# A change to a kernel

A Trainium2 kernel in raw Bass. Each change is traced through the code before it is run; then its result is given, and at the end why.

## The inputs

From the reference program:

~~~python
D_MODEL = 1024
BATCH = 1
SEQ = 256
DEPTH = 1
D_MIX = D_MODEL
RWKV_WIDTH = D_MIX // 2
RWKV_HEAD_DIM = 64
RWKV_HEADS = RWKV_WIDTH // RWKV_HEAD_DIM
DECAY_LORA = 64
ICLR_LORA = 64
GATE_LORA = 128
GLA_V_WIDTH = D_MIX - RWKV_WIDTH
GLA_HEADS = 4
GLA_DV = GLA_V_WIDTH // GLA_HEADS
GLA_DK = GLA_DV // 2
GLA_K_WIDTH = GLA_HEADS * GLA_DK
GLA_GATE_LORA = 16
GLA_TAU = 16.0
GLA_CHUNK = 16
N_GROUPS = 4
EXPERTS_PER_GROUP = 8
N_EXPERTS = N_GROUPS * EXPERTS_PER_GROUP
TOP_K = 2
D_EXPERT = 512
MOE_BLOCK = 128
RMS_EPS = 1e-6
RWKV_GN_EPS = 64e-5
RWKV_SPLITS = (RWKV_WIDTH, RWKV_WIDTH, RWKV_WIDTH, DECAY_LORA, DECAY_LORA, ICLR_LORA, ICLR_LORA, GATE_LORA)
GLA_SPLITS = (GLA_K_WIDTH, GLA_K_WIDTH, GLA_V_WIDTH, GLA_GATE_LORA, GLA_GATE_LORA, GLA_V_WIDTH)
RWKV_COLS = sum(RWKV_SPLITS)
D_IN_PROJ = RWKV_COLS + sum(GLA_SPLITS)
DEPTH_2 = 2
N_EVEN = (DEPTH_2 + 1) // 2
N_ODD = DEPTH_2 // 2
Q_BLOCK = 128
EPS = 1e-6
SB_HEADS = 8
SB_HEAD_DIM = 64
MLA_HEADS = 8
def setup_inputs(seed=0):
    out = dict(first_inputs(seed))
    for name, value in second_inputs(seed + 1).items():
        if name != "x":
            out[name + "_2"] = value
    return out
def setup_inputs(seed=0):
    import zlib
    import numpy as np
    out = dict(_drawn_inputs(seed))
    spreads = {}
    factors = {'rw_ln_b': 4.122,
     'moe_b_coarse': 3.5,
     'moe_b_fine': 3.016,
     'att_q_latent_norm_2': 5.425,
     'att_kv_latent_norm_2': 3.754,
     'att_q_norm_2': 3.385,
     'att_k_norm_2': 4.162,
     'ssm_norm_2': 42.958,
     'ssm_a_re_2': 200.0,
     'dffn_norm_2': 5.68,
     'moe_norm_2': 4.348,
     'ssm_a_im_2': 2.9,
     'ssm_log_dt_2': 2.913,
     'ssm_b_re_2': 2.863,
     'ssm_b_im_2': 3.255,
     'ssm_c_re_2': 2.995,
     'ssm_c_im_2': 2.827}
    for name, (base, spread) in spreads.items():
        noise = np.random.default_rng([zlib.crc32(name.encode()), seed]).standard_normal(out[name].shape)
        drawn = base * np.exp(spread * noise) if base else spread * noise
        out[name] = jnp.asarray(drawn.astype(out[name].dtype))
    for name, factor in factors.items():
        out[name] = (out[name] * factor).astype(out[name].dtype)
    return out
~~~

## The kernel

This version passes the check below. Parts that the changes do not touch are left out, as marked.

~~~python
from contextlib import ExitStack
import numpy as np
import concourse.bass as bass
from concourse import mybir
F32 = mybir.dt.float32
ALU = mybir.AluOpType
ACT = mybir.ActivationFunctionType
AXX = mybir.AxisListType.X
P = 128
T = 256
TT = T // P
D = 1024
KT = D // P
# ... lines 14 to 19 left out
STEP = 4
NSTEP = T // STEP
# ... lines 22 to 102 left out
        self.banks, self.filled, self.emptied = banks, filled, emptied
        self.at, n = {}, 0
# ... lines 105 to 129 left out
def block_kernel(nc, a, out):
    ctx = ExitStack()
    with ctx:
# ... lines 133 to 141 left out
        hT = sb("hT", [P, KT, T])
# ... lines 143 to 160 left out
        low = ctx.enter_context(nc.psum_tensor("low", [P, 4, 512], F32))
# ... lines 162 to 186 left out
        LN = sb("LN", [P, TT, NH, 2, CH], stack=rw)
        MQ = sb("MQ", [P, TT, NH, 2, CH], stack=rw)
        TAM = sb("TAM", [P, TT, NH, P], stack=rw)
        AR = sb("AR", [P, 4, TT, 2, P], stack=rw)
        BK = sb("BK", [P, 2, 4, T], stack=rw)
        BKh = sb("BKh", [P, 2, 4, T], stack=rw)
        Rf = sb("Rf", [P, TT, 4, P], stack=rw)
        GT = sb("GT", [P, NCH, 4, HD], stack=rw)
        Hc = sb("Hc", [P, NCH, 4, HD], stack=rw)
        S = sb("S", [P, NCH, 4, HD], stack=rw)
        kds = sb("kds", [P, 4, T], stack=rw)
        Vt = sb("Vt", [P, TT, W], stack=rw)
        sca = sb("sca", [P, 3, 4 * T], stack=rw)
        kk = sb("kk", [P, 4, T], stack=rw)
        w2 = sb("w2", [P, W], stack=rw)
        a2 = sb("a2", [P, W], stack=rw)
        pT = sb("pT", [P, 15, T], stack=rw)
        raw = sb("raw", [P, 2, 2, T + 2], stack=rw)
        g2 = raw[:, 0].rearrange("p a b -> p (a b)")[:, 0:W]
        both = xn[:, 0, 0:2 * T].rearrange("p (a b) -> p a b", a=2)
        omka = sb("omka", [P, 4], stack=rw)
        mus = sb("mus", [P, 2, 15], stack=rw)
        bon = sb("bon", [P, TT, NH], stack=rw)
        headk = sb("headk", [P, 4, 2], stack=rw)
        Pc = sb("Pc", [P, DIRS, 4 * NCH], stack=rw)
        Yr = xn[:, :, 0:W]
        flat1 = slot[1][:].rearrange("p a b -> p (a b)")
        AM = flat1[:, 0:2048].rearrange("p (t h c) -> p t h c", t=TT, h=NH)
        BKt = flat1[:, 2048:4096].rearrange("p (t i w) -> p t i w", t=TT, i=2)
        X, XT, WM = [sca[:, i, :].rearrange("p (t h c) -> p t h c", t=TT, h=NH) for i in range(3)]
        flat0, flat2, flath = [x[:].rearrange("p a b -> p (a b)") for x in (slot[0], slot[2], hT)]
        ARd = (AR, flat0[:, 0:2048].rearrange("p (k t i c) -> p k t i c", k=4, t=TT, i=2))
        BKd = (BK, flat0[:, 2048:4096].rearrange("p (i k t) -> p i k t", i=2, k=4))
        BKhd = (BKh, flat2[:, 0:2048].rearrange("p (i k t) -> p i k t", i=2, k=4))
        scad = ([sca[:, i, :] for i in range(3)], [flath[:, 0:1024], flath[:, 1024:2048], flat2[:, 2048:3072]])
        gate_ = pT[:, 4:8, :].rearrange("p a b -> p (a b)").rearrange("p (t w) -> p t w", t=TT)
        gain_ = pT[:, 8:12, :].rearrange("p a b -> p (a b)").rearrange("p (t w) -> p t w", t=TT)
        more_ = kk[:, :, :].rearrange("p a b -> p (a b)").rearrange("p (t w) -> p t w", t=TT)
        kkn = Rf[:, :, :, :].rearrange("p a b c -> p (a b c)")
        rw.close()
        slot += [sb(f"slot{i}", [P, KT, FC]) for i in range(3, 6)]
        att = ExitStack()
        sqkT = sb("sqkT", [P, 8, T], stack=att)
        sV = sb("sV", [P, TT, W], stack=att)
        lat = sb("lat", [P, TT, 416], stack=att)
        latT = sb("latT", [P, 3, T], stack=att)
        wq_up = sb("wq_up", [P, 2, NH * MQK], stack=att)
        wkv_up = sb("wkv_up", [P, NH * P], stack=att)
        qh = xn[:, :, 0:NH * MQK].rearrange("p t (h c) -> p t h c", h=NH)
        kh = sb("kh", [P, TT, NH, MQK], stack=att)
        mV = sb("mV", [P, TT, NH, HD], stack=att)
        qhT = sb("qhT", [MQK, NH, T], stack=att)
        khT = sb("khT", [MQK, NH, T], stack=att)
        rp = sb("rp", [P, 3, NH * MR // 2], stack=att)
        sqr = sb("sqr", [P, NH * MQK], stack=att)
        stt = sb("stt", [P, 8, NH], stack=att)
        flat_q = wq_up[:, :, :].rearrange("p a b -> p (a b)")
        pair_of = lambda x: x.rearrange("p (h c) -> p h c", h=2)
        sp_, la = pair_of(flat_q[:, 0:6 * P]), pair_of(flat_q[:, 6 * P:12 * P])
        lf = pair_of(wkv_up[:, 0:6 * P])
        wT = pair_of(kh[:, :, :, :].rearrange("p t h c -> p (t h c)")[:, 0:6 * P])
        mz, mp = pair_of(xn[:, 0, 0:6 * P]), pair_of(xn[:, 1, 0:6 * P])
        pTt = pair_of(lat[:, :, :].rearrange("p a b -> p (a b)")[:, 0:6 * P])
        att.close()
        ssm = ExitStack()
        spare = sb("dense_part", [P, 10, T], stack=ssm)
        uT = sb("uT", [P, 4, STEP, NSTEP], stack=ssm)
        par16 = sb("par16", [P, 24, 16], stack=ssm)
        rot = sb("rot", [P, 2, 16, NSTEP], stack=ssm)
        bL = sb("bL", [P, STEP, 4, 2, P], stack=ssm)
        cL = sb("cL", [P, 16, 2, STEP + 1, 32], stack=ssm)
        lagged = sb("lagged", [P, 4, STEP, P], stack=ssm)
        yT = hT[:, 0:4, :]
        fours = xn[:, :, :].rearrange("p s (j t) -> p (s j) t", j=2)
        halves_of = lambda x, j: x.rearrange("p (j t) -> p j t", j=j)
        bN = flat3(uT).rearrange("p (j k i) -> p j k i", j=16, k=2)
        cT = flat3(rot)[:, 0:1024].rearrange("p (j k i) -> p j k i", j=16, k=2)
        lamF = flat3(lagged)[:, 0:3 * 512].rearrange("p (m t) -> p m t", m=3)
        dec4 = con[:, C0["levf"][0]:C0["levf"][0] + 16 * NSTEP].rearrange("p (j c) -> p j c", j=16)
        spare_ = spare[:, :, :].rearrange("p (m a) b -> p m (a b)", a=2)
        by_part = lambda x: x.rearrange("p (k q c) -> p k q c", k=2, q=4)
        vcos, vsin, vin, hcos = [by_part(fours[:, i, :]) for i in range(4)]
        scanned, hsin = by_part(spare_[:, 0, :]), by_part(spare_[:, 1, :])
        latest = [by_part(spare_[:, 2 + i, :]) for i in range(2)]
        gsig = xn[:, 1, 512:1024]
        gsig2 = spare[:, 0:2, :].rearrange("p a b -> p (a b)")
        ssm.close()
        ffn = ExitStack()
        sg = sb("sg", [P, 2, T], stack=ffn)
        hact = sb("hact", [P, 2, 4, T], stack=ffn)
        lg = sb("lg", [P, TT, 36], stack=ffn)
        lm = sb("lm", [P, TT, 32], stack=ffn)
        top = sb("top", [P, TT, 8], stack=ffn)
        wexp = sb("wexp", [P, TT, N_E1], stack=ffn)
        msk = sb("msk", [P, TT, N_E1], stack=ffn)
        rank = sb("rank", [P, TT, N_E1], stack=ffn)
        cnt = sb("cnt", [P, 3], stack=ffn)
        over = sb("over", [P, 1], mybir.dt.int32, stack=ffn)
        sel = sb("sel", [P, 2, TT, CAP], stack=ffn)
        selT = sb("selT", [CAP, T], stack=ffn)
        xgT = sb("xgT", [P, 2, KT, CAP], stack=ffn)
        sgx = sb("sgx", [CAP, FC], stack=ffn)
        hsb = sb("hsb", [CAP, FC], stack=ffn)
        hTs = sb("hTs", [P, 4, CAP], stack=ffn)
        yacc = sb("yacc", [CAP, D], stack=ffn)
        packed8 = ExitStack()
        xgh = sb("xgh", [P, 2, KT, HALF], stack=packed8)
        selh = sb("selh", [P, 2, TT, CAP], stack=packed8)
        selTh = sb("selTh", [CAP, T], stack=packed8)
        yacch = sb("yacch", [CAP, FC], stack=packed8)
        hTh = hTs[:, :, :].rearrange("p a b -> p (a b)")[:, 0:4 * HALF].rearrange("p (a b) -> p a b", a=4)
        rank_o = sb("rank_o", [P, TT, N_E2], stack=packed8)
        wexp_o = sb("wexp_o", [P, TT, N_E2], stack=packed8)
        cnt8 = sb("cnt8", [P, 4, N_E2], stack=packed8)
        hot = sb("hot", [P, 2, N_E2, N_E2], stack=packed8)
        lineup = sb("lineup", [P, N_E2], mybir.dt.int32, stack=packed8)
        packed8.close()
        yq = sb("yq", [P, D], stack=ffn)
        selTq = sb("selTq", [P, T], stack=ffn)
        hTq = sb("hTq", [P, 4, QUART], stack=ffn)
        hTl = sb("hTl", [P, 4, QUART], stack=ffn)
        slot += [sb(f"slot{i}", [P, KT, FC], stack=ffn) for i in (6, 7)]
        hact_ = hact[:, :, :, :].rearrange("p a b c -> p (a b c)")
        gq, uq = hact_[0:QUART, 0:FC], hact_[0:QUART, FC:2 * FC]
        part = hact_[0:2 * QUART, 2 * FC:4 * FC].rearrange("p (a b) -> p a b", a=2)
        hq = sg[:, :, :].rearrange("p a b -> p (a b)")[0:QUART, :]
        ffn.close()
        first_in = sem("first_in")
        tables_in = sem("tables_in")
        rows_in = sem("rows_in")
        x_in = sem("x_in")
        lora_in = sem("lora_in")
        up_in = sem("up_in")
        ssm_in = sem("ssm_in")
        router_in = sem("router_in")
        slot_in = [sem(f"slot_in{i}") for i in range(8)]
        v_filled, v_emptied = sem("v_filled"), sem("v_emptied")
        s_filled, s_emptied = sem("s_filled"), sem("s_emptied")
        dve_own, act_own = sem("dve_own"), sem("act_own")
        meansq = sem("meansq")
        rooted = sem("rooted")
        half_scaled, half_squares = sem("half_scaled"), sem("half_squares")
        normed = sem("normed")
        gl_arg = sem("gl_arg")
        gl_val = sem("gl_val")
        gl_ops = sem("gl_ops")
        gl_states = sem("gl_states")
        raw_clear = sem("raw_clear")
        raw_ready = sem("raw_ready")
        shifted = sem("shifted")
        gate_in = sem("gate_in")
        lora_act = sem("lora_act")
        kk_sq = sem("kk_sq")
        rk_ready = sem("rk_ready")
        cum = sem("cum")
        cum_exp = sem("cum_exp")
        rw_ops = sem("rw_ops")
        rw_summed = sem("rw_summed")
        rw_kd = sem("rw_kd")
        rw_side = sem("rw_side")
        rw_ends = sem("rw_ends")
        rw_folded = sem("rw_folded")
        tile_mixed = sem("tile_mixed")
        wout_filled, wout_emptied = sem("wout_filled"), sem("wout_emptied")
        pool_own = sem("pool_own")
        inv_start = sem("inv_start")
        mixed = sem("mixed")
# ... lines 354 to 389 left out
        V = Ring(psum[0:4], v_filled, v_emptied, [
# ... lines 391 to 394 left out
            + [("mixT", 2), ("ln2", 2), ("route1", 1), ("ln2b", 2), ("route1b", 1), ("rank1", 1),
               ("att", 4), ("lat", 2), ("q_up", 4), ("kv_up", 4), ("wout2", 3),
               ("dffn", 2), ("wout2b", 1), ("dffnb", 2), ("ffn", 4 * NFC), ("ssm", 4), ("u", 4), ("s5y", 4), ("glu", 3),
# ... lines 398 to 412 left out
        class Experts:
# ... lines 414 to 426 left out
            def items(self, first, last):
                out = []
                for c in range(self.nfc):
                    out += [f"gate{c}"] + [f"hT{c}"] * (not (first and c == 0)) + [f"up{c}"]
# ... lines 431 to 471 left out
        class Mixed:
            def __init__(self):
# ... lines 474 to 492 left out
                for n in range(UNITS + 1):
                    if n:
                        stages.append((("hT", n - 1), 1))
# ... lines 496 to 523 left out
        class Quads:
            def __init__(self):
# ... lines 526 to 532 left out
                for e in range(N_E1):
# ... lines 534 to 544 left out
                    if e == N_E1 - 2:
                        stages.append((("hT", N_E1 - 1), 1))
                    if e < N_E1 - 1:
                        stages.append((("hT", e), 1))
# ... lines 549 to 720 left out
        def _(pe):
# ... lines 722 to 739 left out
            def project_T(o, w, c, width=P):
                for k in range(KT):
                    last = mm(o, w[:, k, c:c + width], hT[:, k, :], k == 0, k == KT - 1)
                return last
            def project(o, w, t, c, n):
                for k in range(KT):
                    last = mm(o, hT[:, k, t * P:t * P + P], w[:, k, c:c + n], k == 0, k == KT - 1)
# ... lines 747 to 991 left out
            def mixed_half(t, c, ks):
                w = arrived(pe, f"o{c}")
                for k in ks:
                    last = mm(wout.bank(2 * t + c)[:, :], hT[:, k, t * P:t * P + P], w[:, k, :], k == 4, k == 3)
# ... lines 996 to 1107 left out
            def gathered(x):
# ... lines 1109 to 1156 left out
                def one(i, k, base, first, last):
# ... lines 1158 to 1161 left out
                    for c in range(x.nfc):
# ... lines 1163 to 1173 left out
                        if f"hT{c}" in at:
                            n = base + at[f"hT{c}"]
                            pe.wait_ge(x.x_emptied, n - 3)
                            turn_hidden(n, ph + at[f"hT{c}"],
# ... lines 1178 to 1185 left out
                        if f"hT{c}" in at:
                            ki, cc = (k, c - 1) if c else (k - 1, x.nfc - 1)
                            down_proj(base + at[f"hT{c}"], cc, 1 - par,
# ... lines 1189 to 1209 left out
            def packed(x):
# ... lines 1211 to 1262 left out
                def turn_hidden(n):
                    ring.landed(pe, ring.at["hid", n])
                    o = ring.claim(pe, ring.at["hT", n])
# ... lines 1266 to 1269 left out
                def down_proj(n):
                    k, c = m.seq[n]
                    w = weights(n, 2)[:].rearrange("p a b -> p (a b)").rearrange("p (t n) -> p t n", t=4)
                    ring.landed(pe, ring.at["hT", n])
# ... lines 1274 to 1349 left out
            def quads(x):
# ... lines 1351 to 1366 left out
                def turn_hidden(e, n):
                    pe.wait_ge(m.hid_ready, n)
                    o = ring.claim(pe, ring.at["hT", e])
# ... lines 1370 to 1373 left out
                def down_proj(e):
                    w = weights(e, 2)[:].rearrange("p a b -> p (a b)").rearrange("p (t n) -> p t n", t=4)
                    ring.landed(pe, ring.at["hT", e])
# ... lines 1377 to 1536 left out
                middle = b[:, 0:T].rearrange("p (h c) -> p h c", h=2)
                mm(middle, cst("after"), blocks(lf)[:, :, 1, :], True, False)
                mm(middle, cst("ones"), blocks(lf)[:, :, 2, :], False, True).then_inc(sticks.filled, 1)
                if hp + 1 < HP:
                    stick_scores(hp + 1)
                    latent_scores(hp + 1)
                pe.wait_ge(p_ready, hp + 1)
                for k in range(2):
                    b = S_.claim(pe, pair_item(f"turned{k}", hp))
                    for i in range(3):
                        last = nc.tensor.transpose(b[:, i * P:i * P + P], mp[:, k, i * P:i * P + P], ident)
                    last.then_inc(S_.filled, 1)
                def weighted(b, left, right):
                    for i, (q, c) in enumerate((((0, T), (0, T)), ((P, T), (T, 3 * P)))):
                        for k in range(2):
                            o = 64 * k
                            last = mm(b[o:o + 64, q[0]:q[1]], left(i, 2 * hp + k), right[:, k, c[0]:c[1]],
                                      i == 0, i == 1)
                    last.then_inc(S_.filled, 1)
                b = S_.claim(pe, pair_item("stick", hp))
                pe.wait_ge(w_ready, hp + 1)
                weighted(b, lambda i, h: sV[:, i, h * 64:h * 64 + 64], wT)
                S_.landed(pe, pair_item("turned1", hp))
                weighted(S_.claim(pe, pair_item("latent", hp)), lambda i, h: mV[:, i, h, :], pTt)
            S_.landed(pe, pair_item("latent", HP - 1))
            sticks.landed(pe, sticks.total - 1)
            latents.landed(pe, latents.total - 1)
            out_proj(("p0", "p1"), "wout2", "dffn")
            turn("dffn", 1)
            turned("dffn")
            def arrivals(u):
                return [loads[f"f{u}_{j}"][1] for j in range(3)]
            hid, out_ = (V.filled, V.emptied, V.at["ffn"]), (S_.filled, S_.emptied, S_.at["ffn"])
            for u in range(NFC + 1):
                if u < NFC:
                    expert_hidden(u % 2, arrivals(u), hid, V.at["ffn"] + 4 * u, (0,))
                if u:
                    expert_down((u - 1) % 2, arrivals(u - 1), hid, out_, V.at["ffn"] + 4 * u - 4, S_.at["ffn"] + 4 * u - 4,
                                "ssm" if u == NFC else None)
                if u < NFC:
                    expert_hidden(u % 2, arrivals(u), hid, V.at["ffn"] + 4 * u, (1, 2, 3))
            pe.wait_ge(s5_mat, 1)
            banks = [S_.claim(pe, S_.at["lag"] + jj) for jj in range(4)]
            for jj in range(4):
                for k in range(2):
                    for q in range(4):
                        j = 4 * jj + q
                        ins = mm(high[32 * q:32 * q + 32, jj, 0:STEP * 32], bN[:, j, k, :], cL[:, j, k, 0:STEP, :],
                                 k == 0, k == 1)
                        if jj == 3 and k:
                            ins.then_inc(S_.filled, 1)
            turn("ssm", 1)
            turned("ssm")
            w = arrived(pe, "s0")
            def s5_u(jj):
                project_T(V.claim(pe, V.at["u"] + jj)[:, 0:T], w, jj * P).then_inc(V.filled, 1)
            def s5_in(jj):
                V.landed(pe, V.at["u"] + jj)
                for q in range(4):
                    S_.claim(pe, S_.at["s5in"] + 4 * jj + q)
                for k in range(2):
                    for step in range(STEP):
                        for q in range(4):
                            o = 32 * q
                            ins = mm(high[:, q, k * NSTEP:k * NSTEP + NSTEP], bL[o:o + 32, STEP - 1 - step, jj, k, :],
                                     uT[o:o + 32, jj, step, :], step == 0, step == STEP - 1)
                            if k and step == STEP - 1:
                                ins.then_inc(S_.filled, 1)
            def s5_near(jj):
                if jj == 0:
                    pe.wait_ge(s5_lagged, 1)
                b = V.claim(pe, V.at["s5y"] + jj)
                for lag in range(STEP):
                    mm(b[:, lag * NSTEP:T], lagged[:, jj, lag, :],
                       uT[:, jj, 0:STEP - lag, :].rearrange("p a b -> p (a b)"), lag == 0, False)
            def s5_out(jj):
                b = V.bank(V.at["s5y"] + jj)
                pe.wait_ge(s5_state, jj + 1)
                for step in range(STEP):
                    for k in range(2):
                        for q in range(4):
                            o = 32 * q
                            last = mm(b[o:o + 32, step * NSTEP + 1:step * NSTEP + NSTEP],
# ... lines 1620 to 1632 stand in the diff
            gl = [slot[loads[n][0]][:].rearrange("p a b -> p (a b)").rearrange("p (t n) -> p t n", t=4)
                  for n in ("s1", "s2")]
            for t in range(TT):
                for c in range(2):
                    if (t, c) == (1, 1):
                        turn("moe", 0)
                    for r, ring, n in ((1, S_, S_.at["glu"] + 2 * t + c), (0, V, out_item("glu", 2 * t + c))):
                        b = ring.claim(pe, n)
                        for k in range(4):
                            last = mm(b[:, :], yT[:, k, t * P:t * P + P], gl[r][:, k, c * 512:c * 512 + 512],
                                      k == 0, k == 3)
                        last.then_inc(ring.filled, 1)
            pe.wait_ge(router_in, 32)
            route("route2", "moe", 0, 36, 8)
            turn("moe", 1)
            route("route2", "moe", 1, 36, 8)
            experts(moe2, V.at["rank2"], packed)
        @block.scalar
        def _(act):
            own = Own(act, act_own)
            def f(o, i, func, bias=0.0, scale=1.0, **k):
                return nc.scalar.activation(o, i, func, bias=bias, scale=scale, **k)
            def root(name, o, i):
                act.wait_ge(meansq, ROOTS.index(name) + 1)
                f(o, i, ACT.Sqrt).then_inc(rooted, 1)
            def empty(n, *moves):
                b = S_.take(act, n)
                for o, pick, scale in moves:
                    last = f(o, pick(b), ACT.Copy, scale=scale)
                last.then_inc(S_.emptied, 1)
            whole = lambda b: b[:, :]
            for t in range(TT):
                root(f"ln1{t}", st[:, 6 + t:7 + t], st[:, 4 + t:5 + t])
            def gla_scores(j):
                empty(S_.at["gl_qk"] + j, (qkT[:, 2 * j:2 * j + 2, :].rearrange("p a b -> p (a b)"), whole,
                                           0.125 if j == 0 else 1.0))
            empty(S_.at["gl_g"], (glT[:, :], lambda b: b[0:32, 0:T], 1.0))
            gla_scores(0)
            V.landed(act, V.at["gl_z"] + 1)
            own(f(ge[:, :, :], gz[:, :, :], ACT.Abs))
            own.settle()
            own(f(ge[:, :, :], ge[:, :, :], ACT.Exp, scale=-1.0))
            own.settle()
            f(ge[:, :, :], ge[:, :, :], ACT.Ln, bias=1.0).then_inc(gl_val, 1)
            gla_scores(1)
            for d in range(DIRS):
                end = 0 if d else CH - 1
                cend = gc[:, d].rearrange("p k (c s) -> p (k c) s", s=CH)[:, :, end]
                along_d = gc[:, d].rearrange("p a b -> p (a b)")
                act.wait_ge(gl_arg, d + 1)
                f(gP[:, d, 0, :], along_d, ACT.Exp, scale=1 / 16)
                f(gP[:, d, 1, :], along_d, ACT.Exp, scale=-1 / 16)
                f(gP[:, d, 2, :], gce[:, d].rearrange("p a b -> p (a b)"), ACT.Exp, scale=1 / 16)
                f(gPc[:, d, :], cend, ACT.Exp, scale=1 / 16).then_inc(gl_val, 1)
            for t in range(TT):
                empty(S_.at["gl_v"] + t, (Vg[:, t, :], whole, 1.0))
            for d in range(DIRS):
                b = S_.take(act, S_.at[f"gl{d}_kt"])
                f(gKt[:, d].rearrange("p a b -> p (a b)"), b[:, :], ACT.Copy).then_inc(S_.emptied, 1)
            for t in range(TT):
                b = S_.take(act, S_.at["gl_og"] + t)
                f(ogs[:, t, :], b[:, :], ACT.Silu).then_inc(S_.emptied, 1)
            root("gla", st[:, 24:32], st[:, 16:24])
            def rw_raw(i):
                m = 2 if RW_ORDER[i] < 7 else 1
                if i < 2:
                    act.wait_ge(raw_clear, 1)
                else:
                    act.wait_ge(shifted, i - 1)
                b = S_.take(act, rw_item(i))
                f(raw[:, i % 2, 0:m, 1:T + 1], b[:, 0:m * T].rearrange("p (a b) -> p a b", a=m), ACT.Copy
                  ).then_inc(S_.emptied, 1)
            def rates(d):
                for i, name in enumerate(("w0", "a0")):
                    for j in range(2):
                        b = S_.take(act, S_.at[f"rw{d}_lora"] + 2 * i + j)
                        for k in range(2):
                            c = 2 * j + k
                            last = f(scad[d][i][:, c * T:c * T + T], b[:, k * T:k * T + T], ACT.Sigmoid,
                                     bias=pcol(name, 4 * d + c))
# ... lines 1713 to 1739 left out
            for d in range(DIRS):
# ... lines 1741 to 1752 left out
                if d:
                    for t in range(TT):
                        empty(S_.at["rw1_gate"] + t, (gate_[:, t, :], whole, 1.0))
                    for j in range(2):
                        empty(S_.at["rw1_mixg"] + j, (hT[:, 4 + 2 * j:6 + 2 * j, :].rearrange("p a b -> p (a b)"),
# ... lines 1758 to 1771 left out
            for t in range(TT):
                b = V.take(act, V.at["mixT"] + t)
                f(hT[:, 0:4, t * P:t * P + P], b[:, :].rearrange("p (k c) -> p k c", k=4), ACT.Copy
# ... lines 1775 to 1874 left out
            for hp in range(HP):
# ... lines 1876 to 1883 left out
                empty(pair_item("stick", hp), (hT[:, hp, :], lambda b: b[:, 0:T], 1.0))
                empty(pair_item("latent", hp), (hT[:, 4 + hp, :], lambda b: b[:, 0:T], 1.0))
# ... lines 1886 to 1908 left out
            for jj in range(4):
                b = V.take(act, V.at["s5y"] + jj)
# ... lines 1911 to 2019 left out
        def _(dve):
# ... lines 2021 to 2063 left out
            def turned(name, t, j):
                b = V.take(dve, tile_item(name, t, j))
                tt(hT[:, 4 * j:4 * j + 4, t * P:t * P + P], b[:, :].rearrange("p (k c) -> p k c", k=4),
# ... lines 2067 to 2436 left out
            def gathered(x):
# ... lines 2438 to 2465 left out
                def one(i, k, base, first, last):
# ... lines 2467 to 2472 left out
                    for c in range(x.nfc):
# ... lines 2474 to 2476 left out
                        if f"hT{c}" in at:
                            take(base + at[f"hT{c}"])
                            vec.tensor_copy(hTs[:, :, :].rearrange("p a b -> p (a b)"),
                                            psum[(ph + at[f"hT{c}"]) % 4][:, :]).then_inc(x.x_emptied, 1)
# ... lines 2481 to 2504 left out
            def packed(x):
# ... lines 2506 to 2514 left out
                def turned_hidden(n):
                    b = ring.take(dve, ring.at["hT", n])
# ... lines 2517 to 2588 left out
            def quads(x):
# ... lines 2590 to 2623 left out
                def hidden_turned(e):
                    b = ring.take(dve, ring.at["hT", e])
# ... lines 2626 to 2906 left out
            def s5_coefficients():
# ... lines 2908 to 2932 left out
                own(tt(cL[:, :, 0, 0, :], t0, t1, ALU.subtract))
                own(tt(t2, t2, t3, ALU.add))
                own.settle()
                own(ts(cL[:, :, 1, 0, :], t2, -1.0, ALU.mult))
# ... lines 2937 to 2940 left out
                for d in range(STEP):
                    c0, c1 = cL[:, :, 0, d, :], cL[:, :, 1, d, :]
# ... lines 2943 to 2947 left out
                    own(tt(cL[:, :, 0, d + 1, :], t0, t1, ALU.add))
                    own(tt(cL[:, :, 1, d + 1, :], t2, t3, ALU.subtract))
# ... lines 2950 to 2997 left out
                do(ts(q(15), q(15), 2.0, ALU.mult))
                do(tt(q(14), q(14), q(14), ALU.mult))
                do(tt(q(14), q(14), q(16), ALU.subtract))
            def s5_tables():
                own(vec.memset(rot[:, 0, :, 0:1], 1.0))
                own(vec.memset(rot[:, 1, :, 0:1], 0.0))
                own(vec.tensor_copy(q(14), q(7)))
                do(vec.tensor_copy(q(15), q(5)))
                doubled()
                doubled()
                n = 1
                while n < NSTEP:
                    c, s = spread(q(14), n), spread(q(15), n)
                    re, mi = rot[:, 0, :, 0:n], rot[:, 1, :, 0:n]
                    ra, rb = rot[:, 0, :, n:2 * n], rot[:, 1, :, n:2 * n]
                    ta, tb = [halves_of(fours[:, i, :], 16)[:, :, 0:n] for i in range(2)]
                    own(tt(ta, mi, s, ALU.mult))
                    own(tt(tb, mi, c, ALU.mult))
                    own(tt(ra, re, c, ALU.mult))
                    own(tt(rb, re, s, ALU.mult))
                    own.settle()
                    own(tt(ra, ra, ta, ALU.subtract))
                    do(tt(rb, rb, tb, ALU.add))
                    doubled()
                    n *= 2
                do(tt(q(19), q(3), q(3), ALU.mult))
                do(tt(q(19), q(19), q(19), ALU.mult))
                do(vec.tensor_copy(dec4, spread(q(19), NSTEP)))
                do(vec.memset(dec4[:, :, 0:1], 0.0))
            beside = {0: s5_arguments, 2: s5_coefficients, 3: s5_along, 4: s5_tables, 5: s5_lags}
            def dense_added(t, c):
                sum_squares(t, c)
                if (t, c) == (0, 1):
                    first_normed("ssm")
                if (t, c) == (1, 0):
                    turned_tile("ssm", 0)
            hid, out_ = (V.filled, V.emptied, V.at["ffn"], silu_done), (S_.filled, S_.emptied, S_.at["ffn"])
            for u in range(NFC + 1):
                if u < NFC:
                    unit_hidden(hid, V.at["ffn"] + 4 * u, 4 * u, u % 2, (0,))
                if u:
                    unit_out(out_, S_.at["ffn"] + 4 * u - 4, 0, lambda t: 1.0, dense_added if u == NFC else None)
                if u < NFC:
                    unit_hidden(hid, V.at["ffn"] + 4 * u, 4 * u, u % 2, (1, 2, 3))
                    dve.sem_inc(gu_read, 1)
                if u < NFC and u in beside:
                    beside[u]()
            dve.wait_ge(S_.emptied, S_.at["ffn"] + 4 * NFC)
            last_normed("ssm")
            turned_tile("ssm", 1)
            dve.wait_ge(S_.filled, S_.at["lag"] + 4)
            for o in range(0, P, 32):
                near = high[o:o + 32, :, 0:STEP * 32].rearrange("p j (s i) -> p j s i", s=STEP)
                into = lagged[o:o + 32, :, :, o:o + 32]
                own(tt(into[:, :, 0, :], near[:, :, 0, :], into[:, :, 0, :], ALU.add))
                vec.tensor_copy(into[:, :, 1:STEP, :], near[:, :, 1:STEP, :]).then_inc(S_.emptied, 1)
            S_.landed(dve, S_.at["lag"] + 3)
            own.settle()
            dve.sem_inc(s5_lagged, 1)
            turns = lambda k, jj: rot[:, k, 4 * jj:4 * jj + 4, :].unsqueeze(1).to_broadcast([P, 2, 4, NSTEP])
            def s5_inputs(jj):
                own.settle()
                dve.wait_ge(S_.filled, S_.at["s5in"] + 4 * jj + 4)
                b = high[:, :, 0:2 * NSTEP].rearrange("p q (k c) -> p k q c", k=2)
                own(tt(vcos, b, turns(0, jj), ALU.mult))
                tt(vsin, b, turns(1, jj), ALU.mult).then_inc(S_.emptied, 4)
                S_.landed(dve, S_.at["s5in"] + 4 * jj + 3)
                own.settle()
                own(tt(vin[:, 0], vcos[:, 0], vsin[:, 1], ALU.add))
                own(tt(vin[:, 1], vcos[:, 1], vsin[:, 0], ALU.subtract))
            def s5_scan(jj):
                own.settle()
                dec = dec4[:, 4 * jj:4 * jj + 4, :].rearrange("p q c -> p (q c)")
                for k in range(2):
                    ins = vec.tensor_tensor_scan(scanned[:, k].rearrange("p q c -> p (q c)"), dec,
                                                 vin[:, k].rearrange("p q c -> p (q c)"), 0.0, ALU.mult, ALU.add)
                    own(ins)
                own.settle()
                own(tt(hcos, scanned, turns(0, jj), ALU.mult))
                own(tt(hsin, scanned, turns(1, jj), ALU.mult))
            def s5_states(jj):
                own.settle()
                if jj > 1:
                    dve.wait_ge(V.filled, V.at["s5y"] + jj - 1)
                o = latest[jj % 2]
                own(tt(o[:, 0], hcos[:, 0], hsin[:, 1], ALU.subtract))
                tt(o[:, 1], hcos[:, 1], hsin[:, 0], ALU.add).then_inc(s5_state, 1)
                own.settle()
            for jj in range(4):
                s5_inputs(jj)
                s5_scan(jj)
                s5_states(jj)
                dve.wait_ge(s5_state, jj + 1)
            for t in range(TT):
                for c in range(2):
                    n = 2 * t + c
                    b = V.take(dve, out_item("glu", n))
                    S_.landed(dve, S_.at["glu"] + n)
                    o = x_sb[:, t, c * 512:c * 512 + 512]
                    do(tt(gsig2, b[:, :], gsig, ALU.mult))
                    tt(o, o, gsig2, ALU.add).then_inc(V.emptied, 1)
                    V.landed(dve, out_item("glu", n))
                    sum_squares(t, c)
                    if n == 2:
                        turned_tile("moe", 0)
                if t == 0:
                    first_normed("moe")
            last_normed("moe")
            def logits2(t):
                b = V.take(dve, tile_item("route2", t))
                vec.tensor_copy(lm[:, t, 0:8], b[:, 0:8]).then_inc(V.emptied, 1)
                V.landed(dve, tile_item("route2", t))
            logits2(0)
            turned_tile("moe", 1)
            two_of(2, 8, 0)
            logits2(1)
            two_of(2, 8, 1)
            own.settle()
            dve.sem_inc(ranked, 1)
            dve.wait_ge(logit_exp, 4)
            do(ts(st[:, 18:20], st[:, 18:20], 1.0, ALU.add))
            do(vec.reciprocal(st[:, 20:22], st[:, 18:20]))
            for t in range(TT):
                top_two(0, 8, t, True)
            ranks(2, moe2, V.at["rank2"])
            either(dve, moe2, True, dense, packed)
_RAW = ["x", "rw_g2", "att_w_q_up_2", "att_w_kv_up_2", "moe_router_2"]
def across(w, width=FC):
    e, k, n = w.shape
    t = w.reshape(e, k // P, P, n // width, width).transpose(0, 3, 2, 1, 4)
    return t.reshape(e * (n // width), P, k // P, width)
def along(w):
    e, k, n = w.shape
    return w.reshape(e * (k // FC), 4, P, n).transpose(0, 2, 1, 3).reshape(-1, P, 4 * n)
def wide(w):
    return w.reshape(w.shape[0], P, -1)
def layout(x):
    col = lambda v: v.reshape(-1, P).T
    f = np.float32
    par = [x["ln1_w"], x["rw_mu"], x["rw_w0_f"], x["rw_w0_b"], x["rw_a0_f"], x["rw_a0_b"], x["rw_k_k"],
           x["rw_k_a"], x["rw_r_k"], x["gla_gb_f"], x["gla_gb_b"], x["ln2_w"], x["att_norm_2"],
           x["att_q_latent_norm_2"], x["att_kv_latent_norm_2"], x["dffn_norm_2"], x["ssm_norm_2"], x["moe_norm_2"],
           x["ssm_d_2"], x["ssm_a_re_2"], x["ssm_a_im_2"], np.broadcast_to(x["ssm_log_dt_2"][0][:, None], (32, 64))]
    rows = [x["rw_ln_w"], x["rw_ln_b"], x["gla_norm_w"], x["ln_f_w"], x["att_q_norm_2"], x["att_k_norm_2"],
            x["moe_b_coarse"], x["moe_b_fine"]]
    gw2 = np.zeros((32, 2, 256), f)
    gw2[0:16, 0] = x["gla_gw2_f"][0]
    gw2[16:32, 1] = x["gla_gw2_b"][0]
    bT = np.zeros((4, 2, 16, 4, 2, 2, 64), f)
    bN = np.zeros((2, 64, 16, 2, 2, 16), f)
    cT = np.zeros((2, 64, 16, 2, 2, 16), f)
    for r, (b, c) in enumerate((("ssm_b_re_2", "ssm_c_re_2"), ("ssm_b_im_2", "ssm_c_im_2"))):
        bb = x[b][0].reshape(4, 4, 2, 64, 16)
        cc = x[c][0].reshape(16, 2, 16, 64)
        for g in range(2):
            bT[:, g, :, :, r, g, :] = bb[:, :, g].transpose(1, 3, 0, 2)
            cT[g, :, :, r, g, :] = cc[:, g].transpose(2, 0, 1)
            bN[g, :, :, r, g, :] = x[b][0].reshape(16, 2, 64, 16)[:, g].transpose(1, 0, 2)
    lam = np.stack([x["ssm_a_re_2"].reshape(32, 64), x["ssm_a_im_2"].reshape(32, 64),
                    np.broadcast_to(x["ssm_log_dt_2"][0][:, None], (32, 64))])
    lam = np.broadcast_to(lam.reshape(3, 4, 4, 1, P), (3, 4, 4, 32, P)).transpose(2, 3, 0, 1, 4)
    w_in, att = x["w_in"], x["att_w_in_2"]
    return {
        "w_in_tiles": across(np.concatenate([w_in[:, :, GL_Q:GL_GATE], w_in[:, :, GL_OG:], w_in[:, :, 0:1536]], 2)),
        "w_in_gate": across(w_in[:, :, GL_GATE:GL_OG], 32)[0],
        "w_in_rest": across(w_in[:, :, 1536:RW_COLS], 384)[0],
        "w_out": across(x["w_out"]),
        "att_w_in_2": across(att[:, :, 0:1536]),
# ... lines 3166 to 3204 left out
~~~

## The check

Each version is built for the chip and then run in the instruction-level simulator with its race detector on. The run must end, and the outputs must be finite and agree with the reference within bounds. A version can fail by a data race, a semaphore race, a deadlock, NaN or inf, wrong values, a read of memory that it has not written, or a refusal by the build. The simulator fills memory that was never written with NaN and refuses most reads of bytes that still belong to an earlier tile. The race detector takes semaphore waits and drains, with what follows from them, as order. Queue order serves between TensorE's matmuls and transposes, except in the row-tile case below; on another engine it does not order a compute instruction's write after an earlier compute instruction's read, whatever the distance. It also counts as data races, when nothing orders them, two engines on one PSUM bank and 32-partition quadrant, reads included; two matmuls from different row tiles of one tiling mode into one bank and quadrant; and two Pool instructions in which different Q7 cores both read or both write the same 16 partitions, the cores being counted from each operand's start partition. A wait on an engine's compute instruction covers its earlier compute instructions. Most reads of SBUF or PSUM bytes last written under another tensor's name are refused, padding included.

## Change 1, to the kernel above

~~~diff
--- before.py
+++ after.py
@@ -1620,13 +1620,15 @@
                                       cL[:, 4 * jj + q, k, step + 1, :], latest[jj % 2][:, k, q, 0:NSTEP - 1],
                                       False, step == STEP - 1 and k == 1)
                 last.then_inc(V.filled, 1)
-            for jj in range(4):
+            s5_u(0)
+            s5_in(0)
+            for jj in range(1, 4):
                 s5_u(jj)
                 s5_in(jj)
-            for jj in range(4):
-                s5_near(jj)
-            for jj in range(4):
-                s5_out(jj)
+                s5_near(jj - 1)
+                s5_out(jj - 1)
+            s5_near(3)
+            s5_out(3)
             V.landed(pe, V.at["s5y"] + 3)
             for n, name in enumerate(("s2", "s1")):
                 arrived(pe, name)
~~~

### Trace

1. The only hunk reorders the PE calls for the four `jj` groups. Before: (u0,in0), (u1,in1), (u2,in2), (u3,in3), near0..3, out0..3. After: u0, in0, u1, in1, near0, out0, u2, in2, near1, out1, u3, in3, near2, out2, near3, out3. It touches ring V (`psum[0:4]`, `v_filled`/`v_emptied`, items "u" and "s5y"), ring S_ ("s5in"), the `high` banks, `s5_state`, `s5_lagged`, `latest` and `uT`. No shape, index or consumer changes.

2. Ring numbering. The item table holds `("u", 4), ("s5y", 4), ("glu", 3)` in that order. Let U = `V.at["u"]`. Then u0..u3 are U..U+3 and s5y0..s5y3 are U+4..U+7. Ring's methods are left out, but printed uses fix the counting: `if jj > 1: dve.wait_ge(V.filled, V.at["s5y"] + jj - 1)` treats filled = n+1 as item n being written. A wait of `n - 3` before filling item n appears in `pe.wait_ge(x.x_emptied, n - 3)`, consistent with four banks.

3. Increments of `V.filled` on PE. `s5_u` ends in `.then_inc(V.filled, 1)` and `s5_out` in `last.then_inc(V.filled, 1)`; `s5_near` has none.
   Old: u0..u3 give U+1..U+4, then s5y0..3 give U+5..U+8.
   New: u0 gives U+1, u1 U+2, s5y0 U+3, u2 U+4, s5y1 U+5, u3 U+6, s5y2 U+7, s5y3 U+8.
   The first two agree with the item numbers; the third does not.

4. Who reads the u banks? DVE, from `dve.sem_inc(s5_lagged, 1)` through the s5 loop, takes no V item before "glu". GPSIMD cannot touch PSUM, as the Trainium skill's PSUM page states. That leaves ScalarE, whose lines before `b = V.take(act, V.at["s5y"] + jj)` are partly left out. Whichever compute engine holds it, taking item U+2 means waiting for filled ≥ U+3.

5. Is that wait still met by u2's projection? In the new order filled reaches U+3 at the last matmul of `s5_out(0)`. PE reaches `s5_u(2)` only afterwards, and its increment makes U+4. The reader of u2 is therefore released by s5y0, and reads bank (U+2)%4 while PE is about to write, or is writing, that bank with `project_T(V.claim(pe, V.at["u"] + 2)[:, 0:T], ...)`.

6. Does another wait restore order? The claim for U+2 asks only for emptied ≥ U-1, long met. `V.landed(pe, V.at["u"] + jj)` in `s5_in(2)` stands after the projection, so it cannot hold the projection behind the early read. Nothing printed orders that read with the eight matmuls. The accesses share one bank and all quadrants, so this is also a bank collision.

7. The same skew repeats. The take of u3 (filled ≥ U+4) is met by u2's fill, ahead of `s5_u(3)`. s5y0 (≥ U+5) is met by s5y1, hence late but safe. s5y1 (≥ U+6) is met by u3's fill, after s5y1 itself. s5y2 needs U+7 and s5y3 U+8, both met correctly.

8. Can it hang first? near0 claims U+4 and needs emptied ≥ U+1, given once u0 is read. near1 needs U+2, near2 U+3, near3 U+4; the u takes supply all of these. `s5_out(0)` needs s5_state ≥ 1, which comes from s5in 0, already issued. `s5_in(1)` claims the `high` banks after DVE's `then_inc(S_.emptied, 4)` for group 0. `s5_states(2)` waits for U+5, reached by s5y1, which needs only state 2. `s5_states(3)` waits for U+6, reached by u3. No cycle appears.

9. `latest` reuse: slot 0 is rewritten for jj=2 after filled U+5, past out0 in PE order; slot 1 for jj=3 after U+6, past out1. PE's matmuls complete in program order, so both hold. S_ keeps its s5in order.

10. Is it a semaphore race instead? All these filled increments come from PE in fixed order, so each threshold has one definite increment. The value is deterministic but names the wrong item. The early read gets old data, so values may be wrong too, but the unordered access is met first.

11. The forecast is a data race on the V bank of u2, between its evacuation and the projection matmuls, certain on every schedule given the ring's fixed item numbers.

Verdict before the run: it fails with a data race (chance of passing: 4 in 100).

### Result

The version failed with a data race.

~~~text
PsumBankConflict: PSUM bank conflict (core 0): Activation READ(low) and the earlier PE WRITE(low) both use PSUM bank 1, partitions 0-31, and nothing orders them: the earlier instruction is PE instruction #4297 and engine Activation is only synchronized with PE instructions through #4289.
Prior Instruction I-7061 :  PE Matmult out=[dt.float32@low_set+512:[[2048, 128], [1, 256]]] in=[dt.float32@hT_set+1792:[[2048, 128], [1, 256]], dt.float32@slot3_set+3840:[[4096, 128], [1, 128]]] start_tensor_calc=False stop_tensor_calc=True tile_size=(128, 128) tile_position=(0, 0)  update:S[v_filled]++1
Current Instruction I-11232 : ACT Activation wait:S[v_filled]>=190 out=[dt.float32@uT_set+512:[[1024, 128], [1, 256]]] in=[dt.float32@low_set+512:[[2048, 128], [1, 4], [4, 64]], 0, 1, 0] func=ActivationFunctionType.Copy  update:S[v_emptied]++1
~~~

## Trying a fix

Step 5 found this: `v_filled`>=190 is U+3, so U is 187. The read into uT+512 takes u2 from bank 189 % 4 = 1, still written by `s5_u(2)` (hT+1792, slot3+3840: k = 7, column 256). The u fills must all precede s5y0.

~~~diff
--- before.py
+++ after.py
@@ -1621,8 +1621,8 @@
                                       False, step == STEP - 1 and k == 1)
                 last.then_inc(V.filled, 1)
-            s5_u(0)
+            for jj in range(4):
+                s5_u(jj)
             s5_in(0)
             for jj in range(1, 4):
-                s5_u(jj)
                 s5_in(jj)
                 s5_near(jj - 1)
~~~

Fills again run u0 to u3, then s5y0 to s5y3, matching the item numbers. All projections also read `hT` before any s5y fill lets ScalarE write `yT`, its alias. Claims need only older items emptied, and `s5_out(jj - 1)` needs a state whose inputs were already issued, so no cycle appears. The remaining risk is a left-out ScalarE temporary in the s5y loop that meets DVE work earlier than before; this is unlikely. Chance of passing: 90 in 100.

The patched version passed the check.

The pass confirms that projecting all four u items first cures the fault; the patched version was not run on a chip. The patch keeps `s5_near` and `s5_out` between later `s5_in` calls, but gives up issuing `s5_u(2)` and `s5_u(3)` behind output work. The forecast's ScalarE write to `yT` rests on a left-out line and is only likely, and `yT` aliases only `hT[:, 0:4, :]`. No other place needs mending.

## Why change 1 failed

The check counts as a race two engines on one PSUM bank and quadrant with nothing between them, and a threshold orders a reader behind whichever fill reaches it. Before the change the u and s5y fills came in item order, so each take's threshold was reached by its own item. After it, the threshold of u2, U+3, was reached by the fill of s5y0, which stands ahead of `s5_u(2)`.

A chip would be harmed (not run): the wait can pass before the projection has finished, so ScalarE can copy old bank contents, and the Trainium skill's PSUM page says overlapping accesses raise `PSUM_COLLISION` and corrupt reads.

The trace in hindsight. The forecast was right. Steps 3 and 5 decided it, and both hold. Step 2 inferred the counting of `Ring` from other printed uses, and step 4 reached ScalarE by elimination because its u takes are left out; the message bears out both. The skew of u3 in step 7 was not reported, since the run stopped at u2. Step 7 calls the late take of s5y0 safe, which holds for its bank; but that take is released before `s5_u(3)` reads `hT`, and its result likely goes to the alias `yT`, a second race. The patched version removes both, because its fill order is again u0 to u3, then s5y0 to s5y3.

To carry over. When producer calls that share one counting semaphore are reordered, list the increments in the new order and match each against the item number its consumer waits for; here a fill from another item released the reader before its bank was written.
